# A change to a kernel

A Trainium2 kernel in raw Bass. Each change is traced through the code before it is run; then its result is given, and at the end why.

## The inputs

From the reference program:

~~~python
D_MODEL = 1024
BATCH = 1
SEQ = 512
DEPTH = 2
GRID_W = 64
CTX_LEN = 256
EPS = 1e-6
RET_HEADS = 8
RET_DV = D_MODEL // RET_HEADS
RET_DK = RET_DV // 2
RET_CHUNK = 128
ROPE_BASE = 10000.0
CONF_WIDTH = D_MODEL // 2
CONF_TAPS = 31
HY_WIDTH = D_MODEL // 2
HY_ORDER = 2
HY_SHORT_TAPS = 3
HY_BANDS = 16
HY_EMB = 2 * HY_BANDS + 1
HY_HIDDEN = 64
HY_DECAY_SHORT_PCT = 0.3
HY_DECAY_LONG_PCT = 1.5
HY_DECAY_TARGET = 1e-2
PEER_HEADS = 8
PEER_NKEYS = 128
PEER_EXPERTS = PEER_NKEYS * PEER_NKEYS
PEER_DKEY = D_MODEL // PEER_HEADS
PEER_TOPK = 16
PEER_TOKEN_BLOCK = 128
N_BRANCH = 3
OFF_Q = 0
OFF_K = OFF_Q + RET_HEADS * RET_DK
OFF_V = OFF_K + RET_HEADS * RET_DK
OFF_G = OFF_V + RET_HEADS * RET_DV
OFF_CONF = OFF_G + RET_HEADS * RET_DV
OFF_HY = OFF_CONF + 2 * CONF_WIDTH
OFF_GATE = OFF_HY + (HY_ORDER + 1) * HY_WIDTH
IN_COLS = OFF_GATE + N_BRANCH * D_MODEL
kernel_name = "hybrid_retention_conformer_hyena_peer_dit"
~~~

The reference program's inputs, by name, type and shape:

~~~text
x: float32 [1, 512, 1024]
c: float32 [1, 1024]
ctx: float32 [1, 256, 1024]
c_ctx: float32 [1024]
ada_w: float32 [2, 1024, 6144]
ada_b: float32 [2, 6144]
norm1_g: float32 [2, 1024]
norm2_g: float32 [2, 1024]
w_in: float32 [2, 1024, 8704]
ret_decay_logit: float32 [2, 2, 8]
ret_gn_g: float32 [2, 1024]
w_br_ret: float32 [2, 1024, 1024]
conf_dw_w: float32 [2, 31, 512]
conf_dw_b: float32 [2, 512]
conf_ln_g: float32 [2, 512]
conf_ln_b: float32 [2, 512]
w_br_conf: float32 [2, 512, 1024]
hy_short_w: float32 [2, 3, 1536]
hy_short_b: float32 [2, 1536]
hy_w1: float32 [2, 33, 64]
hy_b1: float32 [2, 64]
hy_freq: float32 [2, 64]
hy_w2: float32 [2, 64, 64]
hy_b2: float32 [2, 64]
hy_w3: float32 [2, 64, 2048]
hy_b3: float32 [2, 2048]
hy_bias: float32 [2, 2, 512]
w_br_hy: float32 [2, 512, 1024]
w_out: float32 [2, 1024, 1024]
peer_wq: float32 [2, 1024, 1024]
peer_keys: float32 [2, 8, 2, 128, 64]
peer_u: float32 [2, 16384, 1024]
peer_v: float32 [2, 16384, 1024]
final_g: float32 [1024]
~~~

## The kernel

This version passes the check below. Parts that the changes do not touch are left out, as marked.

~~~python
import math
from contextlib import ExitStack
import numpy as np
import concourse.bass as bass
from concourse import mybir
F32 = mybir.dt.float32
U32 = mybir.dt.uint32
F32R = mybir.dt.float32r
BF16 = mybir.dt.bfloat16
ALU = mybir.AluOpType
ACT = mybir.ActivationFunctionType
AX = mybir.AxisListType
ds = bass.ds
P = 128
D = 1024
KC = D // P
# ... lines 17 to 25 left out
NK = 128
# ... lines 27 to 38 left out
        self.sem = stack.enter_context(nc.semaphore(name))
        self.base = 0
    def at(self, n):
        return n + self.base
    def add(self, n):
        self.base += n
def build(nc, xT, cT, ctxT, final_g, ada, mix, peer_u, peer_uv, peer_rows, peer_v, par, hw1, hw2, hw3, keys, k_mats, k_rope,
          k_dec, k_decc, k_feat_x, k_feat_c, k_win_x, k_win_c, k_dft_x, k_dft_c, out):
    stack = ExitStack()
    with stack:
        M0 = -(-(14208 + NPAR + 265) // 8) * 8
# ... lines 50 to 52 left out
        ps = stack.enter_context(nc.psum_tensor("psum", [P, 8, 512], F32))
        spec_d = nc.dram_tensor("spec_scratch", (2, 2, P, 4 * 2 * 512), F32, kind="Internal").ap()
        gate_d = nc.dram_tensor("gate_scratch", (NK, P, SEQ), F32, kind="Internal").ap()
        ctx_rows_d = nc.dram_tensor("ctx_rows_scratch", (2, P, D), F32, kind="Internal").ap()
# ... lines 57 to 60 left out
        loaded = [new(f"weights_loaded_{k}") for k in range(4)]
# ... lines 62 to 77 left out
        u_split, v_split = new("u_split"), new("v_split")
# ... lines 79 to 95 left out
        a_ready, a_free, o_done = new("hidden_ready"), new("hidden_read"), new("outputs_done")
# ... lines 97 to 111 left out
        ring = area(9216, 4, 1024)
# ... lines 113 to 143 left out
        def v_block(l, i):
            return peer_uv[l * NK * P + i * P:l * NK * P + (i + 1) * P, D:2 * D]
# ... lines 146 to 150 left out
        def load_ahead(eng, n):
            at, j = place[0] + 4, 0
            ahead = order[at:at + n]
            while j < len(ahead):
# ... lines 155 to 158 left out
                if kind != "peer" and whole > 4:
                    with eng.Fori(0, whole // 4) as i:
                        for k in range(4):
                            eng.wait_ge(blocks_done.sem, blocks_done.at(4 * i + (j + k + 1)))
                            eng.dma_start(ring[:, k, :], tables[kind][l, ds(4 * i + (first + k), 1)].rearrange("o p n -> p (o n)"))\
                               .then_inc(loaded[k].sem, 16)
                else:
                    for k in range(whole):
                        eng.wait_ge(blocks_done.sem, blocks_done.at(j + k + 1))
                        eng.dma_start(ring[:, k, :], block_of(ahead[j + k])).then_inc(loaded[k].sem, 16)
                j += whole
        def streamed(n, products):
# ... lines 171 to 173 left out
            for k in range(4):
                loaded[k].add(16 * n // 4)
        def pe_linear(pe, first, n, act, T):
            with pe.Fori(0, n // 4) as i:
                for k in range(4):
                    pe.wait_ge(loaded[k].sem, loaded[k].at(16 * i + (4 * first + 16)))
                    pe.wait_ge(bank_free.sem, bank_free.at(4 * i + (first + k + 1)))
                    for kc in range(KC):
                        last = pe.matmul(ps[:, k, 0:T], ring[:, k, kc * P:(kc + 1) * P], act[:, kc, :],
                                         start=kc == 0, stop=kc == KC - 1)
                    last.then_inc(blocks_done.sem, 1)
        def split_tensor(name, at, *shape):
            return nc.alloc_sbuf_tensor_at(name, [P] + list(shape), F32R, offset=sb_at + 4 * at)
        ring_lo = split_tensor("ring_lo", 9216, 4, 1024)
        def pe_products(pe, out, lhs, rhs, first, last):
            for j, (x, y) in enumerate(((0, 0), (0, 1), (1, 0))):
                done = pe.matmul(out, lhs[x], rhs[y], start=first and j == 0, stop=last and j == 2)
            return done
# ... lines 192 to 194 left out
        def dve_rest(dve, x, hi, lo, n):
            for kc in range(x.shape[1]):
                dve.wait_ge(act_a.sem, act_a.at(n + kc + 1))
                last = dve.tensor_tensor(lo[:, kc, :], x[:, kc, :], hi[:, kc, :].bitcast(F32), ALU.subtract)
            last.then_inc(dve_a.sem, 1)
        def act_round_block(act, hi2, j, n, k):
            act.wait_ge(loaded[k % 4].sem, loaded[k % 4].at(4 * j + (16 * (k // 4) + 16)))
            act.wait_ge(blocks_done.sem, blocks_done.at(j + (k - 1)))
            act.activation(hi2[:, k % 2, :], ring[:, k % 4, :], ACT.Copy).then_inc(block_hi.sem, 1)
        def dve_rest_block(dve, hi2, n, k):
            dve.wait_ge(block_hi.sem, block_hi.at(n + (k + 1)))
            dve.tensor_tensor(ring_lo[:, k % 4, :], ring[:, k % 4, :], hi2[:, k % 2, :].bitcast(F32), ALU.subtract)\
# ... lines 207 to 229 left out
        def pe_split_block(pe, hi2, first, n0, j, k, x, T):
            pe.wait_ge(block_lo.sem, block_lo.at(j + (n0 + k + 1)))
            pe.wait_ge(bank_free.sem, bank_free.at(j + (first + k + 1)))
            for kc in range(KC):
                c = slice(kc * P, (kc + 1) * P)
                last = pe_products(pe, ps[:, k, 0:T], (hi2[:, k % 2, c], ring_lo[:, k, c]),
# ... lines 236 to 247 left out
        ctx_h = area(M0 + 37008, D)
        ctx_out = area(8192, D)
        def gather_ctx(pool, table, bufs, first, end, freed=0):
            for q in range(end - first):
# ... lines 252 to 261 left out
        def ctx_dots(dve, bufs, start, first, end, before=None):
            for q in range(first, end):
                x = rows_landed(dve, bufs, start, q, before)
                dve.tensor_tensor_reduce(x, x, ctx_h, 1.0, 0.0, ALU.mult, ALU.add, ctx_weight[:, q:q + 1]).then_inc(ctx_free.sem, 1)
        def ctx_adds(dve, bufs, start, first, end, before=None):
            for q in range(first, end):
# ... lines 268 to 292 left out
        with nc.Block() as block:
            @block.sync
            def _(sp):
                for k in range(4):
                    sp.dma_start(ring[:, k, :], ada[0, k]).then_inc(loaded[k].sem, 16)
# ... lines 298 to 322 left out
        def pe_ada_block(pe, x, c, k):
            pe.wait_ge(loaded[k].sem, loaded[k].at(16 * x + (16 * c + 16)))
            for kc in range(KC):
                last = pe.matmul(ps[0:2, 5 + c, k * P:(k + 1) * P], cs[:, kc, :],
                                 ring[:, k, kc * P:(kc + 1) * P], start=kc == 0, stop=kc == KC - 1)
            last.then_inc(blocks_done.sem, 1)
        def pe_ada_columns(pe, x):
            for c in range(3):
                pe.wait_ge(rows_out.sem, rows_out.at(x + (c + 1)))
                for k in range(4):
                    last = pe.matmul(ada_columns[:, ds(8 * x + (8 * c + 2 * k), 2)],
# ... lines 334 to 416 left out
        def stage_filters(l, s):
# ... lines 418 to 443 left out
            with nc.Block() as block:
# ... lines 445 to 507 left out
                def _(dve):
                    dve.memset(h2[64:65, :], 1.0)
                    dve.wait_ge(filter_in[0].sem, filter_in[0].at(ready))
                    for layer, (bank, h, col) in enumerate(((4, h1, 0), (5, h2, 2))):
# ... lines 512 to 527 left out
                    for n in range(nt):
                        for o in range(2):
# ... lines 530 to 536 left out
                            last = dve.tensor_tensor(ab[:, n, 1, o, :], hb[:, 0, :], hb[:, 1, :], ALU.subtract)
# ... lines 538 to 546 left out
                    for o in range(2):
                        for kt in range(ne):
                            for r in range(2):
# ... lines 550 to 556 left out
                                dve.tensor_tensor(stage(o, kt, 1, r), even, odd, ALU.subtract).then_inc(spectrum_made.sem, 1)
# ... lines 558 to 606 left out
        def stage_norm_split(s, norm, dst, rs, x, split):
            T = T_OF[s]
            hi, lo, hi2 = split
            with nc.Block() as block:
# ... lines 611 to 627 left out
                def _(pe):
                    def product(k, kc):
                        c = slice(kc * P, (kc + 1) * P)
                        return pe_products(pe, ps[:, k, 0:T], (hi2[:, k, c], ring_lo[:, k, c]), (hi[:, kc, :], lo[:, kc, :]),
# ... lines 632 to 645 left out
                def _(dve):
# ... lines 647 to 655 left out
                    for kc in range(KC):
# ... lines 657 to 659 left out
                        dve.tensor_tensor(lo[:, kc, :], dst[:, kc, :], hi[:, kc, :].bitcast(F32), ALU.subtract)\
# ... lines 661 to 666 left out
        def places(s):
# ... lines 668 to 683 left out
            m["project_split"] = (split_tensor("pu_hi" + s, r, KC, T), split_tensor("pu_lo" + s, r + 4096, KC, T),
                                  split_tensor("p_ring_hi" + s, r + 8192, 2, 1024))
            m["merge_split"] = (split_tensor("mu_hi" + s, b + 8192, KC, T), split_tensor("mu_lo" + s, b + 12288, KC, T),
                                split_tensor("m_ring_hi" + s, b + 16384, 2, 1024))
            m["branch_split"] = (split_tensor("hc_hi" + s, r + 2048, 4, T), split_tensor("hc_lo" + s, b + 20600, 4, T),
                                 split_tensor("z_hi" + s, r + 4096, 4, T), split_tensor("z_lo" + s, b + 22648, 4, T))
# ... lines 690 to 692 left out
        late_ctx = dict(both["C"], u=area(r, 8, CTX), qk=area(r + 8192, 8 * CTX), rest=r + 10240, v=area(M0 + 18552, 2, 1024),
                        project_split=(split_tensor("pu_hi_late", r + 2048, KC, CTX), split_tensor("pu_lo_late", r + 4096, KC, CTX),
                                       split_tensor("p_ring_hi_late", r + 6144, 2, 1024)))
        def stage_project(s, m, full, beside=None):
# ... lines 697 to 702 left out
            u_hi, u_lo, hi2 = m["project_split"]
            head_sum = lt[:, 3:5, 0:nt]
            bufs = [area(M0 + 20600 + 1024 * k, D) for k in range(6)]
            late = [area(m["ret"] + 1024 * k, D) for k in range(2)]
            if beside == "adds":
                late = [area(6144, D), area(7168, D)] + late
# ... lines 709 to 712 left out
            with nc.Block() as block:
# ... lines 714 to 730 left out
                def _(pe):
                    pe_linear_after_norm(pe, hi2, n_qk, (u_hi, u_lo), T)
                    with pe.Fori(0, 2) as i:
                        for k in range(4):
                            pe.wait_ge(loaded[k].sem, loaded[k].at(16 * i + (4 * n_qk + 16)))
                            pe.wait_ge(bank_free.sem, bank_free.at(4 * i + (n_qk + k + 1)))
                            for tt in range(nt):
                                for kc in range(KC):
                                    last = pe.matmul(ps[:, k, tt * P:(tt + 1) * P], m["u"][:, kc, tt * P:(tt + 1) * P],
                                                     ring[:, k, kc * P:(kc + 1) * P], start=kc == 0, stop=kc == KC - 1)
                            last.then_inc(blocks_done.sem, 1)
                    if full:
                        pe_split_linear(pe, hi2, 16, 8, 28, (u_hi, u_lo), T)
# ... lines 744 to 764 left out
                def _(dve):
                    def rest(n0):
                        return lambda j, k: dve_rest_block(dve, hi2, j + n0, k)
                    def keep_qk(i, k):
                        dve.wait_ge(blocks_done.sem, blocks_done.at(4 * i + (k + 1)))
                        dve.tensor_copy(qk[:, ds(4 * T * i + (off + k) * T, T)], ps[:, k, 0:T]).then_inc(bank_free.sem, 1)
                    def keep_v(i, k):
# ... lines 772 to 775 left out
                        dve.scalar_tensor_tensor(v[:, :, ds(4 * P * i + k * P, P)], head_sum[:, k % 2].unsqueeze(2).broadcast_to([P, nt, P]),
                                                 -1.0 / DV, x, ALU.mult, ALU.add).then_inc(bank_free.sem, 1)
                    def keep_g(i, k):
                        dve.wait_ge(gate_ready.sem, gate_ready.at(4 * i + (k + 1)))
                        dve.tensor_tensor(g[:, ds(4 * T * i + k * T, T)], ps[:, k, 0:T], tmp[:, k, :], ALU.mult)\
# ... lines 781 to 783 left out
                    def keep_glu(i, k):
                        if k % 2:
                            dve.wait_ge(gate_ready.sem, gate_ready.at(2 * i + (8 + (k + 1) // 2)))
                            dve.tensor_tensor(cp_flat[:, ds(2 * cstep * i + (k // 2) * cstep + HALF, T)],
# ... lines 788 to 790 left out
                    def with_ctx(keep, first):
                        def finish(i, k):
                            keep(i, k)
                            at, end = parts_of[first + 4 * i + k]
                            work = ctx_adds if beside == "adds" else ctx_dots
                            if first < 32:
                                work(dve, bufs, 0, at, end)
                            else:
                                work(dve, late, EARLY, at, end, bufs)
                        return finish if beside else keep
                    def keep_hp(i, k):
                        dve.wait_ge(blocks_done.sem, blocks_done.at(4 * i + (32 + k + 1)))
                        dve.tensor_copy(hp_flat[:, ds(4 * hstep * i + k * hstep + 1, T)], ps[:, k, 0:T]).then_inc(bank_free.sem, 1)
# ... lines 804 to 1100 left out
        def stage_conformer(s, m):
# ... lines 1102 to 1114 left out
            with nc.Block() as block:
# ... lines 1116 to 1120 left out
                def _(pe):
                    def merge_block(i, k):
                        pe.wait_ge(loaded[k].sem, loaded[k].at(16 * i + 16))
                        pe.wait_ge(bank_free.sem, bank_free.at(4 * i + (k + 1)))
                        x = m["u"] if k % 2 == 0 else g
                        for kc in range(KC):
                            last = pe.matmul(ps[:, k, 0:T], ring[:, k, kc * P:(kc + 1) * P], x[:, kc, :],
# ... lines 1128 to 1166 left out
                def _(dve):
                    def merge(i, k):
                        dve.wait_ge(blocks_done.sem, blocks_done.at(4 * i + (k + 1)))
                        dve.wait_ge(gate_ready.sem, gate_ready.at(2 * i + (k + 1) // 2))
                        dve.tensor_tensor(mg[:, ds(2 * T * i + (k // 2) * T, T)], ps[:, k, 0:T], tmp[:, k - 1, :], ALU.mult)\
                           .then_inc(bank_free.sem, 2)
                    def taps(first, n):
                        for tap in range(n):
                            dve.drain()
                            for c in range(CT4):
                                dve.scalar_tensor_tensor(hc[:, c, :], cp_flat[:, ds(first + (tap + c * step), T)],
                                                         w[:, ds(first + (tap + c * TAPS), 1)], hc[:, c, :], ALU.mult, ALU.add)
# ... lines 1179 to 1193 left out
                    dve.tensor_tensor(hc, hc, ps[:, 4, 0:T].unsqueeze(1).broadcast_to([P, 4, T]), ALU.subtract).then_inc(dve_a.sem, 1)
# ... lines 1195 to 1216 left out
        def stage_hyena(s, m):
# ... lines 1218 to 1234 left out
            with nc.Block() as block:
# ... lines 1236 to 1319 left out
                def _(dve):
                    def combine(u, k):
# ... lines 1322 to 1335 left out
                        dve.tensor_tensor(pair[:, 1], even, odd, ALU.subtract).then_inc(dve_b.sem, 1)
# ... lines 1337 to 1342 left out
                        dve.tensor_tensor(pair[:, :, 0, :], pair[:, :, 0, :], cross[:, :, 0, :], ALU.subtract)
# ... lines 1344 to 1346 left out
                        last = dve.tensor_tensor(sums[1][:, k, :, half(u)], pair[:, 0], pair[:, 1], ALU.subtract)
# ... lines 1348 to 1381 left out
        def stage_merge_others(s, m):
# ... lines 1383 to 1387 left out
            u_hi, u_lo, hi2 = m["merge_split"]
            hc_hi, hc_lo, z_hi, z_lo = m["branch_split"]
            with nc.Block() as block:
# ... lines 1391 to 1394 left out
                def _(pe):
                    def merge_block(i, n):
                        k, c, kind = n % 4, n // 3, n % 3
                        pe.wait_ge(block_lo.sem, block_lo.at(12 * i + (n + 1)))
                        w = (hi2[:, k % 2, :], ring_lo[:, k, :])
                        def product(bank, x, first):
                            for j in range(len(x[0])):
                                at = slice((first + j) * P, (first + j + 1) * P)
                                last = pe_products(pe, ps[:, bank, 0:T], [v[:, at] for v in w], [v[j] for v in x],
# ... lines 1404 to 1407 left out
                        if kind < 2:
                            pe.wait_ge(bank_free.sem, bank_free.at(12 * i + (3 * c + 1)))
                            last = product(2 * (c % 2) + kind, chunks(u_hi, u_lo), 0)
# ... lines 1411 to 1438 left out
                def _(dve):
                    def merge(i, c):
# ... lines 1441 to 1447 left out
                        x = mg[:, ds(4 * T * i + c * T, T)]
                        dve.tensor_tensor(x, x, part[:, 2 * (c % 2), :], ALU.add).then_inc(bank_free.sem, 3)
                    dve_rest(dve, m["u"], u_hi, u_lo, 0)
# ... lines 1451 to 1503 left out
        def stage_out(s, m):
            T = T_OF[s]
            def add(dve, i, k):
                x = res_flat[s][:, ds(4 * T * i + k * T, T)]
                gate = mod_flat[:, ds(8 * i + (2 * (16 + k) + SEG[s]), 1)]
# ... lines 1509 to 1529 left out
        gate_half = [area(M0 + 12288 + 8192 * h, NK, 64) for h in range(2)]
# ... lines 1531 to 1541 left out
        ctx_turned = area(M0 + 1024, 2, D)
# ... lines 1543 to 1548 left out
        def stage_select(l, s, with_ada):
# ... lines 1550 to 1553 left out
            CHUNKS = 32
# ... lines 1555 to 1570 left out
            sc, sc2, cand = area(a, 8, 2, NK), area(a + 2048, 8, 2, NK), area(a + 4096, 8, PAIRS)
            cand2 = area(a, 8, PAIRS)
            hot = [area(at, 2, 4, NK) for at in (M0 + 4096, M0 + 5120, a + 5120)]
# ... lines 1574 to 1576 left out
            iota4 = iota.unsqueeze(1).unsqueeze(1).broadcast_to([P, 2, 4, NK])
# ... lines 1578 to 1584 left out
            with nc.Block() as block:
                @block.sync
                def _(sp):
# ... lines 1588 to 1594 left out
                    def load(n, first, end):
                        for k in range(first, end):
# ... lines 1597 to 1599 left out
                            sp.dma_start(ring[:, k % 4, :], source).then_inc(loaded[k % 4].sem, 16)
# ... lines 1601 to 1710 left out
                def _(dve):
                    def hots(t, first, end):
                        if t < 0 or t >= dense:
                            return
                        if t == dense - 1:
                            first, end = (min(chunks_of(t), -(-3 * n * chunks_of(t) // (2 * CHUNKS))) for n in (first, end))
                        for n in range(first, end):
# ... lines 1718 to 1724 left out
                            dve.tensor_tensor(hot[n % 3], iota4, picked_t[:, 0:2, at].unsqueeze(3).broadcast_to([P, 2, 4, NK]),
                                              ALU.is_equal).then_inc(equal_ready.sem, 1)
                    def pick(n):
# ... lines 1728 to 1785 left out
                        dve.tensor_tensor(best, best, total.unsqueeze(2).broadcast_to([P, 8, TOPK]), ALU.subtract)\
# ... lines 1787 to 1797 left out
                        dve.tensor_tensor(shift, low, high, ALU.subtract)
# ... lines 1799 to 1803 left out
                        dve.tensor_tensor(low, low, shift, ALU.subtract)
# ... lines 1805 to 1811 left out
                        dve.drain()
                        hots(o, 30, 32)
                        for width in (8, 4, 2):
                            dve.tensor_tensor(match_halves[:, :, :, 0:width], match_halves[:, :, :, 0:width],
                                              match_halves[:, :, :, width:2 * width], ALU.add)
                            dve.drain()
                        dve.tensor_tensor(picked[:, 0:2, :].rearrange("p r (h k) -> p (r h) k", k=TOPK), match_halves[:, :, :, 0],
                                          match_halves[:, :, :, 1], ALU.add)
                        dve.drain()
                        dve.wait_ge(act_a.sem, act_a.at(n + 1))
                        dve.tensor_reduce(total, best, AX.X, ALU.add)
                        dve.drain()
                        dve.reciprocal(total, total)
                        dve.drain()
                    def weights(out):
                        return dve.tensor_tensor(out, best, total.unsqueeze(2).broadcast_to([P, 8, TOPK]), ALU.mult)
                    dve.memset(by_row[:, :, 4:7, 0:4], LOW)
                    for n in range(dense):
                        pick(n)
                        weights(picked[:, 2, :].rearrange("p (h k) -> p h k", k=TOPK)).then_inc(dve_a.sem, 1)
                        if halved and n == dense - 1:
                            weights(half_gates.rearrange("p (h k) -> p h k", k=TOPK))
                            dve.scalar_tensor_tensor(row_f, picked[:, 0, :], float(NK), picked[:, 1, :], ALU.mult, ALU.add)
                            dve.drain()
                            dve.tensor_scalar(half_ids, row_f, float(l * NK * P), None, ALU.add).then_inc(half_picked.sem, 1)
                            dve.drain()
                    for n in range(dense, nt):
                        t = gathered[n - dense]
                        pick(n)
                        if halved:
                            dve.tensor_tensor(slot_gate(l).rearrange("p (h a) c -> p h a c", h=8)[:, :, :, 0:2],
                                              best.rearrange("p h (a c) -> p h a c", c=2),
                                              total.unsqueeze(2).unsqueeze(3).broadcast_to([P, 8, 8, 2]), ALU.mult)
                        else:
                            gate_to = slot_gate(l)[:, :, 0] if s == "X" else ctx_gates[t]
                            weights(gate_to.rearrange("p (h k) -> p h k", k=TOPK))
                        dve.scalar_tensor_tensor(row_f, picked[:, 0, :], float(NK), picked[:, 1, :], ALU.mult, ALU.add)
                        dve.drain()
                        row_to = row_ids[:, :, 0:2] if halved else row_id[0] if s == "X" else ctx_ids[t]
                        dve.tensor_scalar(row_to, row_f.rearrange("p (a c) -> p a c", c=2) if halved else row_f, float(l * NK * P), None,
                                          ALU.add)
                    if with_ada:
                        dve_ada(dve)
            consts_in.add(16)
            chunks = sum(chunks_of(t) for t in range(dense))
            for half, c in enumerate(gate_stored):
                c.add(16 * (dense - (1 if halved and half else 0)))
            if halved:
                half_picked.add(1)
                half_in.add(64)
            pe_a.add(2 * nt)
            pe_b.add(chunks)
            pe_c.add(dense)
            act_a.add(nt)
            scores_kept.add(2 * nt)
            act_b.add(chunks)
            weighted.add(chunks)
            equal_ready.add(chunks)
            turned.add(dense)
            dve_a.add(dense)
            dve_c.add(nt)
            if with_ada:
                counted_ada()
        h_hi = split_tensor("h_hi", M0 + 28672, KC, TD)
        h_lo = split_tensor("h_lo", M0 + 31744, KC, TD)
        u_ring_hi = split_tensor("u_ring_hi", M0 + 34816, 2, 1024)
        v_ring_hi = split_tensor("v_ring_hi", M0 + 12288, 2, 1024)
        w_parts = split_tensor("w_parts", M0 + 14336, 2, 2 * TD)
        w = area(M0 + 15872, 2, TD)
        gt = area(M0 + 16640, 2, 2, TD)
        h_rows = [area(M0 + 18176 + 1024 * g, D) for g in range(2)]
        o_rows = [area(M0 + 21248 + 1024 * g, D) for g in range(2)]
        slot_a, slot_g, slot_w = (area(M0 + 25344 + 16 * n, 16) for n in range(3))
        zeros = area(M0 + 25472, 512)
        rows = [area(M0 + 2048 * q, 2 * D) for q in range(6)]
        dense_rows = [area(M0 + 1024 * q, D) for q in range(DENSE)]
        match_halves = nc.alloc_sbuf_tensor_at("match_halves", [P, 16, TOPK, TOPK], BF16, offset=sb_at + 4 * (M0 + 8192))[:, :, :, :]
        top_halves = nc.alloc_sbuf_tensor_at("top_halves", [P, 2, 8, TOPK], BF16, offset=sb_at + 4 * (small + 512))[:, :, :, :]
        query_split = {s: (split_tensor("q_hi" + s, M0 + 6144, KC, T_OF[s]), split_tensor("q_lo" + s, at, KC, T_OF[s]),
                           split_tensor("q_ring_hi" + s, M0 + 10240, 2, 1024)) for s, at in (("X", M0 + 12288), ("C", M0 + 8192))}
        def stage_park():
            x = ht["C"]
            with nc.Block() as block:
                @block.tensor
                def _(pe):
                    for t in range(2):
                        for kc in range(KC):
                            last = pe.transpose(ps[:, 2 * t + kc // 4, (kc % 4) * P:(kc % 4 + 1) * P], x[:, kc, P * t:P * t + P], ident)
                        last.then_inc(pe_a.sem, 1)
                @block.scalar
                def _(act):
                    for t in range(2):
                        act.wait_ge(pe_a.sem, pe_a.at(t + 1))
                        act.activation(ctx_turned[:, t, :], ps[:, 2 * t:2 * t + 2, :].rearrange("p a b -> p (a b)"), ACT.Copy)\
                           .then_inc(act_a.sem, 1)
                @block.sync
                def _(sp):
                    for t in range(2):
                        sp.dma_start(ctx_ids_d[t], ctx_ids[t]).then_inc(store_done.sem, 16)
                        sp.dma_start(ctx_gates_d[t], ctx_gates[t]).then_inc(store_done.sem, 16)
                    for t in range(2):
                        sp.wait_ge(act_a.sem, act_a.at(t + 1))
                        sp.dma_start(ctx_rows_d[t], ctx_turned[:, t, :]).then_inc(store_done.sem, 16)
                    sp.wait_ge(store_done.sem, store_done.at(96))
            pe_a.add(2)
            act_a.add(2)
            store_done.add(96)
        def stage_split(l):
            two = l != HALVED
            T = TD_OF[l]
            twice = area(M0 + 4096, KC, 2, P // 2)
            with nc.Block() as block:
                if two:
                    @block.sync
                    def _(sp):
                        sp.dma_start(row_id[1], ctx_ids_d[0]).then_inc(ctx_in.sem, 16)
                        sp.dma_start(gate_in, ctx_gates_d[0]).then_inc(ctx_in.sem, 16)
                        for half in range(2):
                            sp.wait_ge(gate_stored[half].sem, gate_stored[half].at(0))
                        sp.dma_start(h_rows[1], ctx_rows_d[0]).then_inc(ctx_in.sem, 16)
                        sp.wait_ge(ctx_in.sem, ctx_in.at(48))
                @block.scalar
                def _(act):
                    for kc in range(KC):
                        act.activation(h_hi[:, kc, T % P:T], ht["X"][:, kc, 0:T - T % P], ACT.Copy).then_inc(act_a.sem, 1)
                    if not two:
                        act.activation(h_hi[:, :, 0:T % P], ht["X"][:, :, T - T % P:T], ACT.Copy).then_inc(act_a.sem, 1)
                    for half in range(2):
                        act.wait_ge(gate_stored[half].sem, gate_stored[half].at(0))
                    act.wait_ge(pe_a.sem, pe_a.at(1))
# ... lines 1942 to 1954 left out
                                                twice[:, kc].rearrange("p a b -> p (a b)"), ident)
                        last.then_inc(pe_a.sem, 1)
                @block.vector
                def _(dve):
                    for half in range(2):
                        dve.wait_ge(gate_stored[half].sem, gate_stored[half].at(0))
                    if not two:
                        for r in range(2):
                            last = dve.tensor_copy(twice[:, :, r, :], ht["X"][:, :, T:TD])
                        last.then_inc(dve_a.sem, 1)
                        dve.tensor_tensor(fold, ident[:, 0:P // 2], ident[:, P // 2:P], ALU.add)
                        dve.wait_ge(half_in.sem, half_in.at(0))
                        dve.tensor_copy(row_ids[:, :, 2], half_ids_in)
                        dve.tensor_copy(slot_gate(l)[:, :, 2], half_gates_in)
                    dve.memset(zeros, 0.0)
                    for g in range(2):
                        dve.memset(o_rows[g], 0.0)
                    if two:
                        dve.wait_ge(ctx_in.sem, ctx_in.at(48))
                        dve.tensor_copy(slot_gate(l)[:, :, 1], gate_in)
                    for kc in range(KC):
                        dve.wait_ge(act_a.sem, act_a.at(kc + 1))
                        dve.tensor_tensor(h_lo[:, kc, T % P:T], ht["X"][:, kc, 0:T - T % P], h_hi[:, kc, T % P:T].bitcast(F32), ALU.subtract)
                    if not two:
                        dve.wait_ge(act_a.sem, act_a.at(KC + 1))
                        dve.tensor_tensor(h_lo[:, :, 0:T % P], ht["X"][:, :, T - T % P:T], h_hi[:, :, 0:T % P].bitcast(F32), ALU.subtract)
            act_a.add(KC if two else KC + 1)
            pe_a.add(1 if two else 2)
            if not two:
                dve_a.add(1)
            if two:
                ctx_in.add(48)
        def stage_experts(l):
            halved = l == HALVED
            T = TD_OF[l]
            NBUF = 6 if halved else 4
            PER = 4
            gates = slot_gate(l).rearrange("p a g -> p (a g)")
            ids = row_ids.rearrange("p a g -> p (a g)")
            def slots_of(k):
                first = 3 * (k // 2) + k % 2 if halved else 2 * k
                return range(first, first + (1 + k % 2 if halved else 2))
            kinds = order[place[0] + 4:place[0] + 8]
            def walk(eng, step):
                round_slots = len(slots_of(0)) + len(slots_of(1)) + len(slots_of(2)) + len(slots_of(3))
                for k in range(PER):
                    step(0, k, 0)
                with eng.Fori(0, NK // PER - 2) as i:
                    for k in range(PER):
                        step(PER * i + PER, k, round_slots * i + round_slots)
                for k in range(PER):
                    step(NK - PER, k, round_slots * (NK // PER - 1))
            def at_most(b, k, n):
                return not isinstance(b, int) or b + k < n
            def past(b, k, n):
                return not isinstance(b, int) or b + k >= n
            with nc.Block() as block:
                @block.sync
                def _(sp):
                    def load_gates(b, k):
                        sp.dma_start(gt[:, (k // 2) % 2, :, 0:T], gate_d[ds(b + k, 2), :, 0:T].rearrange("i p t -> p i t"))\
                          .then_inc(gates_in[(k // 2) % 2].sem, 16)
# ... lines 2017 to 2031 stand in the diff
                        sp.wait_ge(gate_stored[half].sem, gate_stored[half].at(0))
                    load_gates(0, 0)
                    load_gates(0, 2)
                    load_u(0, 2)
                    walk(sp, step)
                    for k, entry in enumerate(kinds):
                        if k < 2:
                            sp.wait_ge(a_ready.sem, a_ready.at(NK - 1 + k))
                        else:
                            sp.wait_ge(o_done.sem, o_done.at(NK - 3 + k))
                        sp.dma_start(ring[:, k, :], block_of(entry)).then_inc(loaded[k].sem, 16)
                @block.gpsimd
                def _(pool):
                    for q in range(NK * 3 // 2 if halved else NK * 2):
                        if q >= NBUF:
                            pool.wait_ge(rows_free.sem, rows_free.at(q - NBUF + 1))
                        at = ids[:, q:q + 1] if halved else row_id[q % 2][:, q // 2:q // 2 + 1]
                        pool.indirect_dma_start(rows[q % NBUF], None, peer_uv, bass.IndirectOffsetOnAxis(ap=at, axis=0))\
                            .then_inc(rows_in[q % NBUF].sem, 16)
                @block.tensor
                def _(pe):
                    def hidden(b, k):
                        pe.wait_ge(u_split.sem, u_split.at(b + (k + 1)))
                        if past(b, k, 2):
                            pe.wait_ge(a_free.sem, a_free.at(b + (k - 1)))
                        for kc in range(KC):
                            c = slice(kc * P, (kc + 1) * P)
                            last = pe_products(pe, ps[:, 6 + k % 2, 0:T], (u_ring_hi[:, k % 2, c], ring_lo[:, k % 2, c]),
                                               (h_hi[:, kc, 0:T], h_lo[:, kc, 0:T]), kc == 0, kc == KC - 1)
                        last.then_inc(a_ready.sem, 1)
                    def outputs(b, k, end):
                        pe.wait_ge(v_split.sem, v_split.at(b + (k + 1)))
                        pe.wait_ge(w_ready.sem, w_ready.at(b + (k + 1)))
                        for q in range(T // P):
                            first = T % P + q * P
                            for half in range(2):
                                c = slice(half * 512, half * 512 + 512)
                                last = pe_products(pe, ps[:, 2 * q + half, :], (w_parts[:, k % 2, first:first + P], w_parts[:, k % 2, TD + first:TD + first + P]),
                                                   (v_ring_hi[:, k % 2, c], ring_lo[:, 2 + k % 2, c]), False, end)
                        if halved:
                            for half in range(2):
                                c = slice(half * 512, half * 512 + 512)
                                pe.matmul(ps[0:P // 2, 4 + half, :], w_parts[:, k % 2, 0:P // 2], ring_lo[:, 2 + k % 2, c],
                                          start=False, stop=False)
                                last = pe.matmul(ps[:, 4 + half, :], w_parts[:, k % 2, TD - P // 2:TD + P // 2], v_ring_hi[:, k % 2, c],
                                                 start=False, stop=end)
                        last.then_inc(o_done.sem, 1)
                    def step(b, k, at):
                        if at_most(b, k, NK - 2):
                            hidden(b, k + 2)
                        outputs(b, k, isinstance(b, int) and b + k == NK - 1)
                    for bank in range(2 * DENSE):
                        pe.matmul(ps[:, bank, :], zeros[:, 0:P], zeros, start=True, stop=False)
                    hidden(0, 0)
                    hidden(0, 1)
                    walk(pe, step)
                @block.scalar
# ... lines 2089 to 2097 stand in the diff
                        if past(b, k, 2):
                            act.wait_ge(w_ready.sem, w_ready.at(b + (k - 1)))
                        act.activation(w[:, k % 2, 0:T], ps[:, 6 + k % 2, 0:T], ACT.Gelu_apprx_tanh).then_inc(a_free.sem, 1)
                    def round_w(b, k):
                        act.wait_ge(w_gated.sem, w_gated.at(b + (k + 1)))
                        if past(b, k, 2):
                            act.wait_ge(o_done.sem, o_done.at(b + (k - 1)))
                        if halved:
                            act.activation(w_parts[:, k % 2, T:TD], w[:, k % 2, 0:P // 2], ACT.Copy)
                        act.activation(w_parts[:, k % 2, 0:T], w[:, k % 2, 0:T], ACT.Copy).then_inc(w_rounded.sem, 1)
                    def step(b, k, at):
                        if at_most(b, k, NK - 1):
                            round_w(b, k + 1)
                        if at_most(b, k, NK - 3):
                            round_u(b, k + 3)
                        act.wait_ge(dots_ready.sem, dots_ready.at(b + (k + 1)))
                        here = slice(slots_of(k)[0], slots_of(k)[-1] + 1)
                        act.activation(slot_g[:, here], slot_a[:, here], ACT.Gelu_apprx_tanh)\
                           .then_inc(gelu_ready.sem, 1)
                        if at_most(b, k, NK - 2):
                            gelu(b, k + 2)
                        if at_most(b, k, NK - 1):
                            round_v(b, k + 1)
                    round_u(0, 0)
                    round_u(0, 1)
                    round_v(0, 0)
                    gelu(0, 0)
                    gelu(0, 1)
                    round_u(0, 2)
                    round_w(0, 0)
                    walk(act, step)
                @block.vector
                def _(dve):
                    def rest_u(b, k):
                        dve.wait_ge(u_hi.sem, u_hi.at(b + (k + 1)))
                        dve.tensor_tensor(ring_lo[:, k % 2, :], ring[:, k % 2, :], u_ring_hi[:, k % 2, :].bitcast(F32), ALU.subtract)\
                           .then_inc(u_split.sem, 1)
                    def rest_v(b, k):
                        dve.wait_ge(v_hi.sem, v_hi.at(b + (k + 1)))
                        dve.tensor_tensor(ring_lo[:, 2 + k % 2, :], ring[:, 2 + k % 2, :], v_ring_hi[:, k % 2, :].bitcast(F32),
                                          ALU.subtract).then_inc(v_split.sem, 1)
                    def weigh(b, k):
                        if k % 2 == 0:
                            half = (k // 2) % 2
                            dve.wait_ge(gates_in[half].sem, gates_in[half].at(4 * b + (16 * (k // 4) + 16)))
                        dve.wait_ge(a_free.sem, a_free.at(b + (k + 1)))
                        x = w[:, k % 2, 0:T]
                        dve.tensor_tensor(x, x, gt[:, (k // 2) % 2, k % 2, 0:T], ALU.mult).then_inc(w_gated.sem, 1)
                    def rest_w(b, k):
                        dve.wait_ge(w_rounded.sem, w_rounded.at(b + (k + 1)))
                        dve.tensor_tensor(w_parts[:, k % 2, TD:TD + T], w[:, k % 2, 0:T], w_parts[:, k % 2, 0:T].bitcast(F32), ALU.subtract)\
                           .then_inc(w_ready.sem, 1)
                    def dots(b, k):
                        for g, q in enumerate(slots_of(k)):
                            sem = rows_in[q % NBUF]
                            turn = 16 * (q // NBUF) + 16
                            dve.wait_ge(sem.sem, sem.at((4 if halved else 8) * b + turn))
                            x = rows[q % NBUF][:, 0:D]
                            last = dve.tensor_tensor_reduce(x, x, h_rows[g], 1.0, 0.0, ALU.mult, ALU.add, slot_a[:, q:q + 1])
                        last.then_inc(dots_ready.sem, 1)
                    def add_rows(b, k, at):
                        dve.wait_ge(gelu_ready.sem, gelu_ready.at(b + (k + 1)))
                        first, n = slots_of(k)[0], len(slots_of(k))
                        dve.tensor_tensor(slot_w[:, first:first + n], slot_g[:, first:first + n], gates[:, ds(at + first, n)], ALU.mult)
                        dve.drain()
                        for g, q in enumerate(slots_of(k)):
                            dve.scalar_tensor_tensor(o_rows[g], rows[q % NBUF][:, D:2 * D], slot_w[:, q:q + 1], o_rows[g], ALU.mult, ALU.add)\
                               .then_inc(rows_free.sem, 1)
                    def step(b, k, at):
                        if at_most(b, k, NK - 1):
                            weigh(b, k + 1)
                        dots(b, k)
                        if at_most(b, k, NK - 1):
                            rest_w(b, k + 1)
                        if at_most(b, k, NK - 3):
                            rest_u(b, k + 3)
                        if at_most(b, k, NK - 1):
                            rest_v(b, k + 1)
                        add_rows(b, k, at)
                    rest_u(0, 0)
                    rest_u(0, 1)
                    rest_v(0, 0)
                    rest_u(0, 2)
                    weigh(0, 0)
                    rest_w(0, 0)
                    walk(dve, step)
            for k in range(4):
                loaded[k].add(16 * NK // 2)
            place[0] += 4
            for c in (a_ready, a_free, o_done, u_hi, v_hi, u_split, v_split, w_gated, w_rounded, w_ready, dots_ready, gelu_ready):
                c.add(NK)
            for g in gates_in:
                g.add(16 * NK // 4)
            slots = NK * 3 // 2 if halved else NK * 2
            for q in range(NBUF):
                rows_in[q].add(16 * slots // NBUF)
            rows_free.add(slots)
        def stage_merge_experts(l):
            parts = [("X", dense_rows + o_rows[0:1])]
            if l < DEPTH - 1:
                parts.append(("C", [o_rows[1]]))
            with nc.Block() as block:
                if l < DEPTH - 1:
                    @block.sync
                    def _(sp):
# ... lines 2203 to 2211 left out
                def _(pe):
                    pe.wait_ge(act_a.sem, act_a.at(DENSE))
                    for n, (s, tiles) in enumerate(parts):
                        for kc in range(KC):
# ... lines 2216 to 2218 left out
                            for t, x in enumerate(tiles):
                                if l == HALVED and t == 2:
                                    for half, y in enumerate((x, o_rows[1])):
# ... lines 2222 to 2227 left out
                def _(dve):
                    for n, (s, tiles) in enumerate(parts):
# ... lines 2230 to 2252 left out
        def choose(l, s):
            stage_norm_split(s, 1, ht[s], area(small, T_OF[s]), area(M0 + 16384, KC, T_OF[s]), query_split[s])
            def keep(dve, i, k):
                T = T_OF[s]
                return dve.tensor_copy(qp[:, ds(4 * T * i + k * T, T)], ps[:, k, 0:T])
# ... lines 2258 to 2293 left out
def _constants():
# ... lines 2295 to 2300 left out
    mats[:, 2], mats[:, 3], mats[:, 4], mats[:, 5] = 1.0 / D, 1.0 / CW, 1.0 / DV, 1.0
# ... lines 2302 to 2331 left out
def kernel(x, c, ctx, c_ctx, ada_w, ada_b, norm1_g, norm2_g, w_in, ret_decay_logit, ret_gn_g, w_br_ret, conf_dw_w,
# ... lines 2333 to 2368 left out
    arrays = {
# ... lines 2370 to 2372 left out
        "peer_u": A(peer_u).reshape(DEPTH, NK, P, KC, P).transpose(0, 1, 4, 3, 2).reshape(DEPTH, NK, P, D),
        "peer_uv": np.concatenate([A(peer_u), A(peer_v)], 2).reshape(DEPTH * NK * P, 2 * D),
        "peer_rows": A(peer_u).reshape(DEPTH * NK * P, D), "peer_v": A(peer_v).reshape(DEPTH * NK * P, D), "par": np.stack(par),
# ... lines 2376 to 2389 left out
    return np.ascontiguousarray(got.reshape(P, KC, SEQ).transpose(2, 1, 0).reshape(1, SEQ, D))
~~~

## The check

Each version is built for the chip and then run in the instruction-level simulator with its race detector on. The run must end, and the outputs must be finite and agree with the reference within bounds. A version can fail by a data race, a semaphore race, a deadlock, NaN or inf, wrong values, a read of memory that it has not written, or a refusal by the build. The simulator fills memory that was never written with NaN and refuses most reads of bytes that still belong to an earlier tile.

## Change 1, to the kernel above

~~~diff
--- before.py
+++ after.py
@@ -2017,15 +2017,15 @@
                     def step(b, k, at):
                         if at_most(b, k, NK - 3):
                             load_u(b, k + 3)
-                        if past(b, k, 1) and at_most(b, k, NK - 1):
-                            sp.wait_ge(o_done.sem, o_done.at(b + k))
-                            sp.dma_start(ring[:, 2 + (k + 1) % 2, :], peer_uv[ds((b + (l * NK + k + 1)) * P, P), D:2 * D])\
-                              .then_inc(loaded[2 + (k + 1) % 2].sem, 16)
+                        if at_most(b, k, NK - 2):
+                            sp.wait_ge(v_split.sem, v_split.at(b + (k + 1)))
+                            sp.dma_start(ring[:, 2 + k % 2, :], peer_uv[ds((b + (l * NK + k + 2)) * P, P), D:2 * D])\
+                              .then_inc(loaded[2 + k % 2].sem, 16)
                         if k % 2 == 1 and at_most(b, k, NK - 4):
                             sp.wait_ge(w_ready.sem, w_ready.at(b + (k + 1)))
                             load_gates(b, k + 3)
                     def load_u(b, k):
-                        sp.wait_ge(a_ready.sem, a_ready.at(b + (k - 1)))
+                        sp.wait_ge(u_split.sem, u_split.at(b + (k - 1)))
                         sp.dma_start(ring[:, k % 2, :], peer_u[l, ds(b + k, 1)].rearrange("o p n -> p (o n)"))\
                           .then_inc(loaded[k % 2].sem, 16)
                     for half in range(2):
@@ -2089,9 +2089,13 @@
                 def _(act):
                     def round_u(b, k):
                         act.wait_ge(loaded[k % 2].sem, loaded[k % 2].at(8 * b + (16 * (k // 2) + 16)))
+                        if past(b, k, 2):
+                            act.wait_ge(a_ready.sem, a_ready.at(b + (k - 1)))
                         act.activation(u_ring_hi[:, k % 2, :], ring[:, k % 2, :], ACT.Copy).then_inc(u_hi.sem, 1)
                     def round_v(b, k):
                         act.wait_ge(loaded[2 + k % 2].sem, loaded[2 + k % 2].at(8 * b + (16 * (k // 2) + 16)))
+                        if past(b, k, 2):
+                            act.wait_ge(o_done.sem, o_done.at(b + (k - 1)))
                         act.activation(v_ring_hi[:, k % 2, :], ring[:, 2 + k % 2, :], ACT.Copy).then_inc(v_hi.sem, 1)
                     def gelu(b, k):
                         act.wait_ge(a_ready.sem, a_ready.at(b + (k + 1)))
~~~

### Trace

1. Hunks in diff order.
- SP `step`: the V load moves from block b+k+1, gated by `o_done.at(b + k)`, to block b+k+2, gated by `v_split.at(b + (k + 1))`. It touches `ring[:, 2 + k % 2, :]`, `peer_uv` rows, and `loaded[2]`/`loaded[3]`.
- SP `load_u`: the wait changes from `a_ready.at(b + (k - 1))` to `u_split.at(b + (k - 1))`. It touches `ring[:, k % 2, :]` and `loaded[0]`/`loaded[1]`.
- ACT `round_u`: gains a wait on `a_ready` before it writes `u_ring_hi`.
- ACT `round_v`: gains a wait on `o_done` before it writes `v_ring_hi`.

2. V load count and rows. The old guard gave blocks 2 to 127: `past(b, k, 1)` with target k+1, last b+k = 126. The new guard `at_most(b, k, NK - 2)` admits b+k = 0 to 125, so targets are again 2 to 127. In the `Fori`, b = 4i+4 with i = 0 to 29, so b+k runs from 4 to 123 and loads 6 to 125. The final four steps start at 124, and only k = 0 and 1 load, giving 126 and 127. The row start `(b + (l * NK + k + 2)) * P` names that same block. Slot `2 + k % 2` equals `2 + (k + 2) % 2`. Each of slots 2 and 3 still gets 63 loads here, so `loaded[k].add(16 * NK // 2)` still agrees with one preload plus 63. Counts and indices hold.

3. Could the new ACT waits close a cycle? In the preamble, `round_u(0, 2)` waits `a_ready.at(1)`. That is `hidden(0, 0)`, which needs `u_split.at(1)` from `rest_u(0, 0)`, which needs the first `round_u`. All of these stand earlier. In step 10, `round_u(10, 3)`-style work targets block 13 and waits for 12 hiddens, meaning block 11. PE issues hidden 11 in its step 9, before outputs 9. Its `u_split` 12 comes from DVE step 8 and its `a_free` 10 from the gelu in ACT step 7. For V, `round_v` of block 11 waits `o_done` 10, that is outputs 9, and `round_w` of block 11 already waited for the same value earlier in the same ACT step. At the end, `round_v` of block 127 waits for outputs 125, whose `w_ready` and `v_split` come from DVE step 124. No cycle appears.

4. Do the new waits protect the high halves? `u_ring_hi[:, 0]` for block 2 is written after `a_ready.at(1)`, so hidden 0 has finished reading it. `v_ring_hi[:, 0]` for block 2 is written after `o_done.at(1)`, so outputs 0 are complete. Those increments are attached to the last matmul, and the Trainium skill states (TensorE: Matmul & The Clock Gate) that matmuls complete in program order. The high halves are covered.

5. Which bytes does an early DMA overwrite? The input buffer is `ring = area(9216, 4, 1024)`. The low half is `ring_lo = split_tensor("ring_lo", 9216, 4, 1024)`, placed at `sb_at + 4 * at`. The body of `area` is left out, so are the two coordinates the same? The printed layout joins the two helpers in one word map: `w_parts` is a split tensor at M0+14336, and `w = area(M0 + 15872, 2, TD)` follows exactly. The gap is 1536 words, which is 4·TD for TD = 384, and `h_hi` to `h_lo` is 3072 = 8·384 words. `u_ring_hi` and `v_ring_hi` are likewise set among areas by the same M0 offsets. Therefore `ring_lo[:, j, :]` occupies the same 4096 bytes per partition as `ring[:, j, :]`. `rest_u` is an in-place subtraction, leaving the residual where the block was.

6. Who still reads those bytes after `u_split`? `hidden` uses `ring_lo[:, k % 2, c]` as a stationary operand in `pe_products`, index pair (1, 0), for all eight `kc`. It begins only after `pe.wait_ge(u_split.sem, u_split.at(b + (k + 1)))`. Thus `u_split` announces the start of the PE's use of the slot, while `a_ready` announces its end.

7. First trip. SP calls `load_u(0, 2)` before its walk. The wait is now `u_split.at(1)`, met when `rest_u(0, 0)` finishes. SP then issues a DMA write of block 2 into `ring[:, 0, :]`. PE's `hidden(0, 0)` is released by that same value 1 and reads `ring_lo[:, 0, :]`. Does any other SP wait order the DMA behind that read? The preceding SP lines wait on `gate_stored` and issue `load_gates(0, 0)` and `load_gates(0, 2)`; none waits on this stage's `a_ready`. The new ACT `a_ready` wait comes after `loaded[0]`, so it delays the reader of the new block, not the DMA that writes it. The write and the PE read are unordered.

8. Middle trip, b+k = 10. SP loads U block 13 into slot 1 after `u_split.at(12)`, the split of block 11. Hidden 11 reads `ring_lo[:, 1, :]` after that same count. The gates wait on odd k concerns `w_ready` and comes after the load in program order; the one from step 9, `w_ready.at(10)`, orders only through block 9's weights, not hidden 11. The overlap repeats.

9. V side, step 0. `v_split.at(1)` releases both the DMA of block 2 into `ring[:, 2, :]` and, together with `w_ready.at(1)`, `outputs(0, 0)`. The latter reads `ring_lo[:, 2, c]`, the same bytes. The former `o_done` wait was the ordering edge, and SP has none in its place. In the last trip, block 127 goes into slot 3 after `v_split` of 125, while outputs 125 may still be reading. This is the same fault in a second place.

10. Can the DMA's own latency count as protection? Its roughly 2 µs fixed cost is timing, not an ordering edge. The V read also waits for `w_ready`, so real overwriting before the read is plausible and would give block 2's raw rows in place of a residual.

11. Is there a semaphore race besides? Slot 0's next U increment is for block 4, gated by `u_split.at(3)`, which needs `round_u(0, 2)` and hence the full 16 of load 2. Increments on each `loaded` stay serial. Nothing is found there.

12. Weighing: the unordered DMA write against the PE read of `ring_lo` is present on every schedule from `load_u(0, 2)` on, and recurs for V. Wrong values would be only a consequence and depend on timing. No deadlock, bad index or illegal operand was found. The forecast is that the race detector reports a data race in SBUF on ring slot 0, or on a V slot.

Verdict before the run: it fails with a data race (chance of passing: 3 in 100).

### Result

The version read memory that it had not written, or went out of bounds.

~~~text
RuntimeError: Attempt to read data for sbuf tensor ring_lo_49 (id: 8) accessed memory that's potentially conflicting with
  - kept (line 50, 
~~~

## Why change 1 failed

Another version passed the same check. Against the failing version:

~~~diff
--- before.py
+++ after.py
@@ -1874,6 +1874,8 @@
                 counted_ada()
         h_hi = split_tensor("h_hi", M0 + 28672, KC, TD)
         h_lo = split_tensor("h_lo", M0 + 31744, KC, TD)
+        u_lo = [split_tensor(f"u_lo_{k}", at, 1, 1024) for k, at in enumerate((6144, 8192))]
+        v_lo = split_tensor("v_lo", M0 + 25984, 2, 1024)
         u_ring_hi = split_tensor("u_ring_hi", M0 + 34816, 2, 1024)
         v_ring_hi = split_tensor("v_ring_hi", M0 + 12288, 2, 1024)
         w_parts = split_tensor("w_parts", M0 + 14336, 2, 2 * TD)
@@ -2056,7 +2058,7 @@
                             pe.wait_ge(a_free.sem, a_free.at(b + (k - 1)))
                         for kc in range(KC):
                             c = slice(kc * P, (kc + 1) * P)
-                            last = pe_products(pe, ps[:, 6 + k % 2, 0:T], (u_ring_hi[:, k % 2, c], ring_lo[:, k % 2, c]),
+                            last = pe_products(pe, ps[:, 6 + k % 2, 0:T], (u_ring_hi[:, k % 2, c], u_lo[k % 2][:, 0, c]),
                                                (h_hi[:, kc, 0:T], h_lo[:, kc, 0:T]), kc == 0, kc == KC - 1)
                         last.then_inc(a_ready.sem, 1)
                     def outputs(b, k, end):
@@ -2067,11 +2069,11 @@
                             for half in range(2):
                                 c = slice(half * 512, half * 512 + 512)
                                 last = pe_products(pe, ps[:, 2 * q + half, :], (w_parts[:, k % 2, first:first + P], w_parts[:, k % 2, TD + first:TD + first + P]),
-                                                   (v_ring_hi[:, k % 2, c], ring_lo[:, 2 + k % 2, c]), False, end)
+                                                   (v_ring_hi[:, k % 2, c], v_lo[:, k % 2, c]), False, end)
                         if halved:
                             for half in range(2):
                                 c = slice(half * 512, half * 512 + 512)
-                                pe.matmul(ps[0:P // 2, 4 + half, :], w_parts[:, k % 2, 0:P // 2], ring_lo[:, 2 + k % 2, c],
+                                pe.matmul(ps[0:P // 2, 4 + half, :], w_parts[:, k % 2, 0:P // 2], v_lo[:, k % 2, c],
                                           start=False, stop=False)
                                 last = pe.matmul(ps[:, 4 + half, :], w_parts[:, k % 2, TD - P // 2:TD + P // 2], v_ring_hi[:, k % 2, c],
                                                  start=False, stop=end)
@@ -2134,11 +2136,11 @@
                 def _(dve):
                     def rest_u(b, k):
                         dve.wait_ge(u_hi.sem, u_hi.at(b + (k + 1)))
-                        dve.tensor_tensor(ring_lo[:, k % 2, :], ring[:, k % 2, :], u_ring_hi[:, k % 2, :].bitcast(F32), ALU.subtract)\
+                        dve.tensor_tensor(u_lo[k % 2][:, 0, :], ring[:, k % 2, :], u_ring_hi[:, k % 2, :].bitcast(F32), ALU.subtract)\
                            .then_inc(u_split.sem, 1)
                     def rest_v(b, k):
                         dve.wait_ge(v_hi.sem, v_hi.at(b + (k + 1)))
-                        dve.tensor_tensor(ring_lo[:, 2 + k % 2, :], ring[:, 2 + k % 2, :], v_ring_hi[:, k % 2, :].bitcast(F32),
+                        dve.tensor_tensor(v_lo[:, k % 2, :], ring[:, 2 + k % 2, :], v_ring_hi[:, k % 2, :].bitcast(F32),
                                           ALU.subtract).then_inc(v_split.sem, 1)
                     def weigh(b, k):
                         if k % 2 == 0:
~~~

The low halves of the split share their bytes with the blocks: `ring = area(9216, 4, 1024)` and `split_tensor("ring_lo", 9216, 4, 1024)`. `rest_u` and `rest_v` subtract in place. After change 1, SP reloads a slot on `u_split` or `v_split`, the same counts that let PE begin reading `ring_lo`. With `load_u(0, 2)`, `u_split.at(1)` releases both the DMA into `ring[:, 0, :]` and `hidden(0, 0)`. `v_split.at(1)` releases the load of V block 2, while `outputs(0, 0)` also waits for `w_ready`. When the DMA writes first, the bytes belong to `kept`, likely the tensor behind `ring`, and the read as `ring_lo` is refused. The message does not say whether a U or a V slot was met.

The failing rule comes from the check and the message. In the passing kernel `a_ready` and `o_done` held the DMA until PE had read.

The repair gives the residuals their own places, `u_lo` and `v_lo`, and redirects writers and readers. `u_split` and `v_split` then mark the last read of `ring`. The ACT waits on `a_ready` and `o_done` keep `rest_u` and `rest_v` from overwriting residuals early. This cures the fault.

A chip would be exposed too: the Trainium skill (Trainium Architecture — The Big Picture) calls unsynced concurrent access a real hazard, and PE could multiply raw rows. Not run there.

The trace in hindsight. Steps 5 to 9 reached the cause, and their counts hold on recounting, but step 12 named the wrong class. It forecast that "the race detector reports a data race in SBUF" without asking which test meets the fault first. Step 5 had already shown two tensors over the same bytes, and the check says that it "refuses most reads of bytes that still belong to an earlier tile". Together these give a second outcome: once the DMA has written through `ring`, a read through `ring_lo` is refused.

Step 10 came closest. It found overwriting before the read plausible on the V side, since `outputs` also waits for `w_ready`, yet concluded only that PE would read "block 2's raw rows in place of a residual". In this simulator such a read is stopped. Which report would come first was not certain from the code, but the refusal deserved weight beside the race.

The V fault of step 9 is absent from the passing version, where `outputs` reads `v_lo`.

To carry over. When a change moves a DMA's wait from the reader's completion to the producer's, check whether the produced data lies in the DMA's own target under another tensor name. If it does, this check may report the lost ordering as a read of another tensor's bytes and not as a race.
